# A change to a kernel

A Trainium2 kernel in raw Bass. Each change is traced through the code before it is run; then its result is given, and at the end why.

## The inputs

From the reference program:

~~~python
D_MODEL = 1024
BATCH = 1
SEQ = 512
DEPTH = 1
CHUNK = 64
SGU_BLOCK = 128
D_A = 1024
A_GROUPS = 8
A_GROUP_DIM = D_A // A_GROUPS
D_B = 1024
POOL_WINDOWS = (2, 4, 8, 16)
B_GROUPS = len(POOL_WINDOWS)
B_GROUP_DIM = D_B // B_GROUPS
D_C = 1024
CONV_WIDTH = 3
N_BRANCH = 3
SPLIT_SIZES = (D_A, D_A, D_A, D_B, D_B, D_C, D_C, D_C, D_C, N_BRANCH * D_MODEL)
N_IN = sum(SPLIT_SIZES)
SPLIT_OFFSETS = tuple(int(o) for o in np.cumsum(SPLIT_SIZES)[:-1])
RMS_EPS = 1e-6
LN_EPS = 1e-5
DEPTH_2 = 2
N_EVEN = (DEPTH_2 + 1) // 2
N_ODD = DEPTH_2 // 2
EPS = 1e-6
W_A = 1024
S5_GROUP = 16
S5_GROUPS = W_A // S5_GROUP
S5_STATE = 64
S5_DT_MIN = 1e-3
S5_DT_MAX = 1e-1
W_B = 1024
CONV_K = 31
EV_INNER = W_A + W_B
EV_IN = 2 * W_A + 3 * W_B
GLA_HEADS = 4
GLA_DV = 2048
GLA_DK = GLA_DV // 2
GLA_HK = GLA_DK // GLA_HEADS
GLA_HV = GLA_DV // GLA_HEADS
GLA_LOWRANK = 16
GLA_TAU = 16.0
GLA_CHUNK = 64
OD_IN = 2 * GLA_DK + 2 * GLA_DV + GLA_LOWRANK
_drawn_inputs = setup_inputs
def setup_inputs(seed=0):
    out = dict(first_inputs(seed))
    for name, value in second_inputs(seed + 1).items():
        if name != "x":
            out[name + "_2"] = value
    return out
def setup_inputs(seed=0):
    import zlib
    import numpy as np
    out = dict(_drawn_inputs(seed))
    spreads = {}
    factors = {'sgu_ln_g': 4.017,
     'sgu_ln_b': 8.0,
     'sgu_b': 3.22,
     'pool_b': 8.0,
     'conv_b': 8.0,
     's5_lambda_re_2': 200.0,
     's5_b_glu_2': 8.0,
     'conv_ln_b_2': 3.204,
     's5_lambda_im_2': 28.376,
     's5_log_dt_2': 30.528,
     's5_b_re_2': 38.88,
     's5_b_im_2': 39.656,
     's5_c_re_2': 39.024,
     's5_c_im_2': 38.84}
    for name, (base, spread) in spreads.items():
        noise = np.random.default_rng([zlib.crc32(name.encode()), seed]).standard_normal(out[name].shape)
        drawn = base * np.exp(spread * noise) if base else spread * noise
        out[name] = __import__('jax').numpy.asarray(drawn.astype(out[name].dtype))
    for name, factor in factors.items():
        out[name] = (out[name] * factor).astype(out[name].dtype)
    return out
~~~

## The kernel

This version passes the check below. Parts that the changes do not touch are left out, as marked.

~~~python
from contextlib import ExitStack
import numpy as np
import concourse.bass as bass
from concourse import mybir
F32 = mybir.dt.float32
F32R = mybir.dt.float32r
U32 = mybir.dt.uint32
ALU = mybir.AluOpType
ACT = mybir.ActivationFunctionType
P = 128
SEQ = 512
D = 1024
KT = D // P
# ... lines 14 to 27 left out
T4 = 4
NCH = SEQ // T4
# ... lines 30 to 33 left out
PAIRS = D // (2 * S5_GROUP)
# ... lines 35 to 52 left out
def _add(name, chunks=0, side=0, a=0, d=0, lo=None):
    JOBS.append((name, chunks, side, a, d, lo))
def _section(name, a=0, d=0, chunks=4):
    for u in range(2):
        _add(f"{name}.{u}", chunks, 0, a, d)
_add("params", side=1, a=3)
_add("h_t.0", side=4, lo=("h", 4))
_add("h_t.1", side=4, lo=("h", 8))
_section("a_v", a=4)
_add("c_t", side=1, a=2)
_section("a_u", a=4)
_section("a_z", a=4)
for _i in range(4):
    _add(f"w_t.{_i}", side=1, a=2, d=2)
_add("sgu_t", side=1, a=2)
_section("g0", a=4)
for _i in range(2):
    _add(f"k.{_i}", side=1, a=4)
for _i in range(2):
    _add(f"sgu.{_i}", side=1, d=4)
# ... lines 73 to 75 left out
for _i in range(2):
    _add(f"pool.{_i}", side=1, d=4)
# ... lines 78 to 85 left out
_section("w_out", d=4)
_add("u_t.0", side=4, lo=("h", 20))
_add("u_t.1", side=4, lo=("h", 24))
_add("b_val.0", 4, 0, 4)
_add("b_gate.0", 4, 0, 4)
_section("a_in", a=4)
for _u in range(2):
    _add(f"s5_t.{_u}", side=1, a=4)
for _i in range(4):
    _add(f"s5_z.{_i}", side=1, a=4)
_add("b_val.1", 4, 0, 4)
_add("b_gate.1", 4, 0, 4)
# ... lines 98 to 106 stand in the diff
_add("var", a=1)
_add("ev_a.1", 4, 0, 4)
_section("pw", d=4)
_section("ev_b", d=4)
_add("u2_t.0", side=4, lo=("h", 44))
_add("u2_t.1", side=4, lo=("h", 48))
_add("lr", a=1)
NAMES = [j[0] for j in JOBS]
def _sum(column, upto):
    return sum(j[column] for j in JOBS[:upto])
def chunks_before(name):
# ... lines 118 to 120 left out
def side_after(name, k=0):
    i = NAMES.index(name)
    return _sum(2, i) + (k if k else JOBS[i][2])
def act_after(name, k=0):
    i = NAMES.index(name)
    return _sum(3, i) + (k if k else JOBS[i][3])
# ... lines 127 to 140 left out
    before = 16 * (N_STATIC // RING) + 32
    return h * 80 + before + {V_AT: 16, R_AT: 32, QK_AT: 48 if last else 64, QK_AT + 4: 80}[at]
W_IN = {n: i * D for i, n in enumerate(
    ["a_u", "a_v", "a_z", "b_p", "b_z", "c_h", "c_b", "c_c", "c_z", "g0", "g1", "g2"])}
EV_IN = {n: i * D for i, n in enumerate(["a_in", "a_z2", "b_val", "b_gate", "b_z2"])}
# ... lines 146 to 148 left out
    def inc(self, instruction):
        instruction.then_inc(self.sem, 1)
        self.n += 1
        return self.n
    def wait(self, n=None):
        self.eng.wait_ge(self.sem, self.base + (self.n if n is None else n))
def three_branch_s5_gla_kernel(nc, a, out):
    ctx = ExitStack()
    with ctx:
# ... lines 158 to 165 left out
        for name, size in (("WR", 16384), ("WH", 16384), ("WL", 16384), ("HH", 16384), ("HL", 16384),
                           ("YH", 16384), ("YL", 16384), ("R1", 17344), ("R2", 16384), ("R3", 16384),
                           ("R4", 16384), ("R5", 16384), ("R6", 8192), ("ident", 512), ("PRM", 4 * 8 * N_VEC),
# ... lines 169 to 171 left out
        def put(name, where, shape, dt=F32, skip=0):
            return nc.alloc_sbuf_tensor_at(name, [P, *shape], dt, offset=at[where] + skip, align_bytes=4)
# ... lines 174 to 176 left out
        HH = put("HH", "HH", [KT, SEQ], F32R)
        HL = put("HL", "HL", [KT, SEQ], F32R)
        YH = put("YH", "YH", [KT, SEQ], F32R)
        YL = put("YL", "YL", [KT, SEQ], F32R)
# ... lines 181 to 183 left out
        XN0 = put("XN0", "R1", [TT, D])
        V = put("V", "R1", [TT, D])
        CH = put("CH", "R1", [KT, PPAD + SEQ])
        U = put("U", "R2", [KT, SEQ])
        X = put("X", "R3", [TT, D])
        WIN = put("WIN", "R3", [3, PPAD + SEQ])
        M = put("M", "R4", [KT, SEQ])
        XN1 = put("XN1", "R4", [TT, D])
        G = put("G", "R5", [KT, SEQ])
        LNROWS = put("LNROWS", "R5", [2, D])
        SGW = put("SGW", "R5", [SGU_GROUPS, P], skip=8192)
        SGWT = put("SGWT", "R6", [SGU_GROUPS, P])
        SGB = put("SGB", "R6", [SGU_GROUPS, P], skip=4096)
        PW = put("PW", "R6", [4, 2, 256])
        FROW = put("FROW", "R6", [D])
        PR = put("PR", "R6", [3, P])
        GRE = put("GRE", "YH", [PAIRS, 5, S5_GROUP])
        GNI = put("GNI", "YH", [PAIRS, 5, S5_GROUP], skip=10240)
        TM = put("TM", "YH", [PAIRS, 64], skip=20480)
        CRAW = put("CRAW", "YH", [2, 4, P], skip=28672)
        KS = put("KS", "YH", [PAIRS // 2, T4, S5_GROUP], skip=28672)
        WST = put("WST", "R4", [2, PAIRS, T4, S5_GROUP])
        BRAW = put("BRAW", "R5", [2, PAIRS, S5_GROUP], skip=12288)
        WTS = put("WTS", "R3", [2, PAIRS, 64])
        PT = put("PT", "R3", [2, PAIRS, S5_GROUP])
        DT2 = put("DT2", "R3", [PAIRS, 64], skip=4096)
        LS = put("LS", "R6", [20, PAIRS], skip=1536)
        LAM = put("LAM", "LAM", [3, PAIRS])
        DCOL = put("DCOL", "SMALL", [PAIRS])
        INVC = put("INVC", "SMALL", [PPAD], skip=128)
        MJ = put("MJ", "SMALL", [4], skip=192)
        MJ8 = put("MJ8", "SMALL", [2, 4], skip=208)
        ST1 = put("ST1", "SMALL", [2, PAIRS])
        ST2 = put("ST2", "PRM", [2, PAIRS])
        STAT = put("STAT", "SMALL", [4, 4], skip=272)
        BNA = put("BNA", "SMALL", [4, 2], skip=336)
        EPS = put("EPS", "SMALL", [2], skip=368)
        BNS = put("BNS", "R6", [TT, 2, 6])
        CP = put("CP", "R1", [KT, CPAD + SEQ])
        UT = put("UT", "R2", [PAIRS, NCH])
# ... lines 224 to 230 stand in the diff
        BZ = put("BZ", "R5", [KT, SEQ])
        XN2 = put("XN2", "R5", [TT, D])
        MU = put("MU", "R6", [SEQ])
        RS = put("RS", "R6", [SEQ])
        ONES = put("ONES", "R6", [P], skip=2048)
        GLUV = put("GLUV", "R6", [2, NC], skip=4096)
        GATEV = put("GATEV", "R4", [2, NC])
        SQ = put("SQ", "R3", [KT, SEQ])
        TAB = put("TAB", "R6", [2, PAIRS, SEG_CH])
        LAM64 = put("LAM64", "R6", [3, PAIRS], skip=4096)
        Q0 = put("Q0", "R6", [2, PAIRS, SEG_CH // 2], skip=4608)
        SEG1 = put("SEG1", "R5", [2, PAIRS, SEG])
        SEG2 = put("SEG2", "R5", [2, PAIRS, SEG], skip=2048)
        SEGV = put("SEGV", "R5", [2, 2, PAIRS - PP, SEG], skip=4096)
# ... lines 245 to 251 stand in the diff
        BC = put("BC", "R1", [2, SEQ], skip=8192)
        ET = put("ET", "R1", [2, SEQ], skip=12288)
        LWR = put("LWR", "R4", [KT, LOWRANK], skip=8192)
        LWH = put("LWH", "R4", [KT, P], F32R)
        LWL = put("LWL", "R4", [KT, P], F32R, skip=4096)
        QD = put("QD", "R4", [2, SEQ])
        KE = put("KE", "R4", [2, SEQ], skip=4096)
        KD1 = put("KD1", "R4", [2, TT, CHUNK], skip=8192)
        KTK = put("KTK", "R4", [TT, 2, P], skip=12288)
        PROW1 = put("PROW1", "R4", [D])
        V2 = put("V2", "R5", [TT, HV])
        RR = put("RR", "R5", [4, SEQ], skip=8192)
        ATS = put("ATS", "R6", [TT, P])
        CMASK = put("CMASK", "R6", [P], skip=2048)
        SMASK = put("SMASK", "R6", [2 * SEQ], skip=2560)
        GU = put("GU", "R6", [HK], skip=6656)
# ... lines 268 to 270 left out
        OH = put("OH", "YH", [4, SEQ], F32R)
        OL = put("OL", "YH", [4, SEQ], F32R, skip=8192)
        ST = put("ST", "YL", [2, 2, HV])
        ON = put("ON", "YL", [TT, HV], skip=8192)
        KX = put("KX", "YL", [2, SEQ], skip=8192)
        QX = put("QX", "YL", [2, SEQ], skip=12288)
        PS = ctx.enter_context(nc.psum_tensor("PS", [P, 8, NC], F32))
        def bank(name, m):
            return PS[:, 4 * (NAMES.index(name) % 2) + m, :]
# ... lines 280 to 282 left out
        d_x1 = nc.dram_tensor("d_x1", [SEQ, D], F32, kind="Internal").ap()
        w_loaded = [sem(f"w_loaded{i}") for i in range(RING)]
        w_hi, w_lo, weights_used = sem("w_hi"), sem("w_lo"), sem("weights_used")
        banks_act, banks_dve, side_done = sem("banks_act"), sem("banks_dve"), sem("side_done")
        act_seq, dve_seq, pool_seq = sem("act_seq"), sem("dve_seq"), sem("pool_seq")
        h_hi, h_lo, y_hi, y_lo = sem("h_hi"), sem("h_lo"), sem("y_hi"), sem("y_lo")
# ... lines 289 to 311 left out
        carried, fixed_pool, fixed_dve = sem("carried"), sem("fixed_pool"), sem("fixed_dve")
# ... lines 313 to 330 left out
        def col(name, kt, n=1):
# ... lines 332 to 335 left out
        def correction(b, ri, q, slot):
            seg = S[:, :, FB * b:FB * b + FB, :].rearrange("p r g (s j) -> p r g s j", j=SEG_CH)
            shape = [P, FB, SEG - 1, SEG_CH - 1]
            return (FIX[:, slot], seg[:, ri, :, 1:SEG, 0:SEG_CH - 1],
                    TAB[:, q, FB * b:FB * b + FB, 0:SEG_CH - 1].unsqueeze(2).to_broadcast(shape),
                    seg[:, ri ^ q, :, 0:SEG - 1, SEG_CH - 1:SEG_CH].to_broadcast(shape),
                    ALU.subtract if (ri, q) == (0, 1) else ALU.add)
# ... lines 343 to 346 left out
        def _(sp):
# ... lines 348 to 353 left out
            for name, n in rows:
                src = a[name][0] if name == "conv_w" else a[name]
                sp.dma_start(PR[r0:r0 + 8 * n, 0, :], src.rearrange("k (r p) -> (k r) p", p=P)).then_inc(prm_in, 16)
# ... lines 357 to 361 left out
            def halves_out(dst, src, which):
                for g in range(2):
                    half = slice(64 * g, 64 * g + 64)
                    sp.dma_start(dst[half, :, half], src(half)).then_inc(which, 16)
            def chunk(n, src, first=False):
# ... lines 367 to 369 left out
                sp.dma_start(WR[:, slot, :, :], src.rearrange("(k p) n -> p k n", p=P)).then_inc(w_loaded[slot], 16)
            def c_tables():
                for i, name in enumerate(("s5_c_re_2", "s5_c_im_2")):
                    src = a[name][0].rearrange("(t r g) p n -> r g p t n", r=8, g=2)
                    for r in range(8):
                        for g in range(2):
                            sp.dma_start(CRAW[16 * r:16 * r + 16, i, :, 64 * g:64 * g + 64], src[r, g]).then_inc(c_in, 16)
            def unit(name, src, col0):
                for q in range(4):
                    chunk(chunks_before(name) + q, src[q * 2 * P:(q + 1) * 2 * P, col0:col0 + NC])
            def section(name, src, col0, rows=D):
                n0 = chunks_before(name + ".0")
                per = rows // (2 * P)
                if n0 < RING:
                    for u in range(2):
                        if u:
                            c_tables()
                        for q in range(per):
                            chunk(n0 + u * per + q, src[q * 2 * P:(q + 1) * 2 * P, col0 + u * NC:col0 + (u + 1) * NC])
                    return
                with sp.Fori(0, 2) as u:
                    for q in range(per):
                        slot = q % RING
                        sp.wait_ge(w_lo, u * per + (n0 + q - RING + 1))
                        sp.dma_start(WR[:, slot, :, :],
                                     src[q * 2 * P:(q + 1) * 2 * P, bass.ds(u * NC + col0, NC)]
# ... lines 396 to 410 left out
            sp.wait_ge(banks_act, act_after("w_t.3"))
# ... lines 412 to 417 left out
            sp.wait_ge(side_done, side_after("sgu.1"))
# ... lines 419 to 427 left out
            sp.wait_ge(side_done, side_after("pool.1"))
            sp.dma_start(FROW[:, :], a["final_g"].rearrange("(o n) -> o n", o=1).broadcast_to([P, D])).then_inc(frow_in, 16)
# ... lines 430 to 445 left out
            unit("b_val.1", ev_in, EV_IN["b_val"] + NC)
            unit("b_gate.1", ev_in, EV_IN["b_gate"] + NC)
            sp.wait_ge(side_done, side_after("s5_z.3"))
            def vt_in_half(i):
                sp.dma_start(VT[i][:, :, :, :].rearrange("p r g n -> p r (g n)"),
                             d_g[:, :, 16 * i:16 * i + 16, :].rearrange("p r g n -> p r (g n)")).then_inc(vt_in, 16)
            def t6_in_half(i):
                sp.dma_start(T6[i][:, :, :].rearrange("p g n -> p (g n)"),
                             d_tm[:, 16 * i:16 * i + 16, :].rearrange("p g n -> p (g n)")).then_inc(t6_in, 16)
            vt_in_half(0)
            t6_in_half(0)
# ... lines 457 to 467 stand in the diff
            sp.wait_ge(sq_used, KT)
            sp.dma_start(X1[:, :, :], tokens(d_x1)).then_inc(x1_in, 16)
            sp.wait_ge(ya_final, 8)
            sp.dma_start(LWR[:, :, :], a["od_w_in_2"][0][:, 6 * D:6 * D + LOWRANK].rearrange("(k p) n -> p k n", p=P)).then_inc(lw_in, 16)
            section("pw", a["conv_w_pw_2"][0], 0)
            section("ev_b", ev_out[D:2 * D, :], 0)
            sp.wait_ge(weights_used, used_after("pw.1"))
            sp.dma_start(PROW0[:, :], a["norm_post_2"][0:1, :].broadcast_to([P, D])).then_inc(prow0_in, 16)
            od_in, od_out = a["od_w_in_2"][0], a["od_w_out_2"][0]
            def head_chunk(n, j, pieces):
                sp.wait_ge(w_lo, n + (j - RING + 1))
                for c0, width, src in pieces:
                    sp.dma_start(WR[:, j % RING, :, c0:c0 + width],
                                 src.rearrange("(k p) n -> p k n", p=P)).then_inc(w_loaded[j % RING], 16)
# ... lines 482 to 509 left out
            sp.dma_start(PROW1[:, :], a["norm_post_2"][1:2, :].broadcast_to([P, D])).then_inc(prow1_in, 16)
# ... lines 511 to 515 left out
        def _(pool):
# ... lines 517 to 542 left out
            for g in range(2):
                for j in range(T4):
# ... lines 545 to 557 left out
            ts(l[K], l[K], ROUND, -1.0, ALU.subtract, ALU.mult)
# ... lines 559 to 580 left out
            tt(l[F1], l[T1], l[T2], ALU.subtract)
# ... lines 582 to 589 left out
            def cmul(ore, oim, xre, xim, yre, yim, signs=(ALU.subtract, ALU.add)):
# ... lines 591 to 605 left out
            tt(l[T1], l[T1], l[T2], ALU.subtract)
# ... lines 607 to 610 left out
            tt(LAM[:, 0, :], l[T2], l[DEN], ALU.subtract)
            ts(LAM[:, 1, :], l[IM], 2.0, None, ALU.mult, ALU.bypass)
            ts(LAM[:, 2, :], l[IM], -2.0, None, ALU.mult, ALU.bypass)
            pool.wait_ge(banks_act, act_after("c_t"))
            for k in range(4):
                cmul(GRE[:, :, k + 1, :], GNI[:, :, k + 1, :], GRE[:, :, k, :], GNI[:, :, k, :],
                     wide(l[LR_]), wide(l[LI_]), signs=(ALU.add, ALU.subtract))
# ... lines 618 to 631 left out
            pool.wait_ge(side_done, side_after("w_t.3"))
            for ri in range(2):
                pool.tensor_copy(WST[:, ri, :, 0:T4 - 1, :],
                                 WST[:, ri, :, T4 - 1:T4, :].to_broadcast([P, PAIRS, T4 - 1, S5_GROUP])).then_inc(pool_rep, 1)
            pool.wait_ge(side_done, side_after("sgu.1"))
# ... lines 637 to 649 left out
            while n < SEG_CH:
# ... lines 651 to 653 left out
                for i, (y0, y1, op) in enumerate(((by[0], by[1], ALU.subtract), (by[1], by[0], ALU.add))):
# ... lines 655 to 662 left out
            pool.wait_ge(banks_act, act_after("s5_z.3"))
# ... lines 664 to 697 left out
            for n, (b, ri) in enumerate(FIX_POOL):
                for q in range(2):
# ... lines 700 to 703 left out
                    if q and n in (FIX_HALF - 1, len(FIX_POOL) - 1):
                        o.then_inc(fixed_pool, 1)
                        pool.wait_ge(fixed_pool, 1 + (n > FIX_HALF))
# ... lines 707 to 725 left out
        def _(act):
# ... lines 727 to 734 left out
            def split(count=4):
                for n in range(state["chunk"], min(state["chunk"] + count, N_STATIC)):
# ... lines 737 to 739 left out
                    act.activation(WH[:, n % RING, :, :], WR[:, n % RING, :, :], ACT.Copy).then_inc(w_hi, 1)
                state["chunk"] = min(state["chunk"] + count, N_STATIC)
            def rms_tile(x, t, junk, sq, std):
                act.activation(junk, x, ACT.Square, accum_out=STAT[:, 0, t:t + 1]).then_inc(sq, 1)
                act.wait_ge(sq, t + 1)
                act.activation(STAT[:, 1, t:t + 1], STAT[:, 0, t:t + 1], ACT.Sqrt, scale=1.0 / D, bias=EPS[:, 0:1]).then_inc(std, 1)
            def turned(job, kt0, vec, before=None):
                for m in range(4):
                    act.wait_ge(side_done, side_after(job, m + 1))
                    act.activation(HH[:, kt0 + m, :], bank(job, m), ACT.Copy, scale=col(vec, kt0 + m)).then_inc(h_hi, 1)
            def hsplit(n, j0, count, value):
                for j in range(j0, j0 + count):
                    act.wait_ge(w_loaded[j % RING], value)
                    act.wait_ge(weights_used, n + (j - RING + 1))
                    act.activation(WH[:, j % RING, :, :], WR[:, j % RING, :, :], ACT.Copy).then_inc(w_hi, 1)
            def evac(job, outs, func, waits=None, inc=banks_act, **kw):
                act.wait_ge(weights_used if job in UNITS else side_done,
                            used_after(job) if job in UNITS else side_after(job))
                for m, o in enumerate(outs):
                    if waits:
                        waits(m)
                    extra = {k: v(m) for k, v in kw.items()}
                    act.activation(o, bank(job, m), func, **extra).then_inc(inc, 1)
            def via_tmp(job, func, to=TMP, **kw):
                act.wait_ge(weights_used, used_after(job))
                for m in range(4):
# ... lines 766 to 768 left out
                    act.activation(to[:, state["hi"] % 2, :], bank(job, m), func, **extra).then_inc(banks_act, 1)
                    state["hi"] += 1
            def y_halves(ready, count, src, kts):
                for kt in kts:
                    act.wait_ge(ready, count(kt))
                    act.activation(YH[:, kt, :], src(kt), ACT.Copy).then_inc(y_hi, 1)
# ... lines 775 to 778 left out
            act.wait_ge(side_done, side_after("params"))
            for i, n in enumerate((116, 128, 120)):
                act.activation(PRM[:, 128 * i:128 * i + n], bank("params", i)[:, 0:n], ACT.Copy).then_inc(banks_act, 1)
            act.wait_ge(banks_act, act_after("params"))
# ... lines 783 to 786 left out
            for i, name in enumerate(("sgu_ln_g", "sgu_ln_b")):
                act.dma_start(LNROWS[:, i, :], a[name].broadcast_to([P, D])).then_inc(ln_in, 16)
            act.dma_start(SGW[:, :, :], a["sgu_w"][0].rearrange("g i j -> i g j")).then_inc(sg_in, 16)
            act.dma_start(SGB[:, :, :].rearrange("p g i -> p (g i)"),
                          a["sgu_b"].rearrange("o g i -> o (g i)").broadcast_to([P, D])).then_inc(bs_in, 16)
# ... lines 792 to 797 left out
            def v_free(m):
                act.wait_ge(side_done, side_after("h_t.1"))
            split()
            evac("a_v.0", [V[:, m, 0:NC] for m in range(4)], ACT.Gelu_apprx_tanh, waits=v_free)
            split()
            evac("a_v.1", [V[:, m, NC:D] for m in range(4)], ACT.Gelu_apprx_tanh)
            act.wait_ge(side_done, side_after("c_t"))
            act.activation(GRE[:, :, 0, :], bank("c_t", 0).rearrange("p (r q) -> p r q", q=S5_GROUP), ACT.Copy).then_inc(banks_act, 1)
            act.activation(GNI[:, :, 0, :], bank("c_t", 1).rearrange("p (r q) -> p r q", q=S5_GROUP), ACT.Copy,
                           scale=-1.0).then_inc(banks_act, 1)
            split()
            evac("a_u.0", [U[:, m, :] for m in range(4)], ACT.Gelu_apprx_tanh)
            split()
            evac("a_u.1", [U[:, 4 + m, :] for m in range(4)], ACT.Gelu_apprx_tanh)
# ... lines 812 to 815 left out
            via_tmp("a_z.0", ACT.Silu)
            split()
            via_tmp("a_z.1", ACT.Silu)
            act.wait_ge(pool_t, 1)
            for i in range(4):
                act.wait_ge(side_done, side_after(f"w_t.{i}"))
                for ri in range(2):
                    act.activation(WTS[0:64, ri, 8 * i:8 * i + 8, :],
                                   bank(f"w_t.{i}", 2 * ri)[0:64, :].rearrange("p (r n) -> p r n", r=8),
                                   ACT.Copy).then_inc(banks_act, 1)
            for m in range(2):
                if not m:
                    act.wait_ge(side_done, side_after("sgu_t"))
                act.activation(SGWT[:, 4 * m:4 * m + 4, :], bank("sgu_t", m).rearrange("p (g i) -> p g i", g=4),
                               ACT.Copy).then_inc(banks_act, 1)
            split()
            act.wait_ge(v_done, 4)
            evac("g0.0", [G[:, m, :] for m in range(4)], ACT.Sigmoid)
            split()
            evac("g0.1", [G[:, 4 + m, :] for m in range(4)], ACT.Sigmoid)
            for i in range(2):
                act.wait_ge(side_done, side_after(f"k.{i}"))
                if i:
                    act.wait_ge(lagged, 1)
                for m in range(4):
                    half, r0 = slice(64 * (m % 2), 64 * (m % 2) + 64), 8 * (m // 2)
                    act.activation(KS[half, r0:r0 + 8, :, :], bank(f"k.{i}", m)[half, :].rearrange("p (r l q) -> p r l q", r=8, l=T4),
                                   ACT.Copy).then_inc(banks_act, 1)
# ... lines 844 to 847 left out
            evac("b_p.0", [CH[:, m, PPAD:] for m in range(4)], ACT.Copy)
            split()
            evac("b_p.1", [CH[:, 4 + m, PPAD:] for m in range(4)], ACT.Copy)
# ... lines 851 to 854 left out
            evac("b_z.0", [CH[:, m, PPAD:] for m in range(4)], ACT.Silu)
            split()
            evac("b_z.1", [CH[:, 4 + m, PPAD:] for m in range(4)], ACT.Silu)
# ... lines 858 to 861 left out
            evac("g1.0", [G[:, m, :] for m in range(4)], ACT.Sigmoid)
            split()
            evac("g1.1", [G[:, 4 + m, :] for m in range(4)], ACT.Sigmoid)
            split()
            act.wait_ge(y_lo, 16)
            evac("c_h.0", [CH[:, m, PPAD:] for m in range(4)], ACT.Copy)
            split()
            evac("c_h.1", [CH[:, 4 + m, PPAD:] for m in range(4)], ACT.Copy)
# ... lines 870 to 875 left out
            evac("g2.0", [G[:, m, :] for m in range(4)], ACT.Sigmoid)
            split()
            evac("g2.1", [G[:, 4 + m, :] for m in range(4)], ACT.Sigmoid)
# ... lines 879 to 883 left out
            via_tmp("c_z.0", ACT.Silu)
            y_halves(tmp_free, lambda kt: 8 + kt + 1, lambda kt: U[:, kt, :], range(4))
            split()
            via_tmp("c_z.1", ACT.Silu)
# ... lines 888 to 890 left out
            for u in range(2):
                for kt in range(4 * u, 4 * u + 4):
                    act.wait_ge(m_acc, 8 + kt + 1)
                    act.activation(HH[:, kt, :], M[:, kt, :], ACT.Copy).then_inc(h_hi, 1)
# ... lines 895 to 909 left out
            evac("b_val.0", [CP[:, m, CPAD:] for m in range(4)], ACT.Copy)
            split()
            via_tmp("b_gate.0", ACT.Sigmoid, GATEV)
            for u in range(2):
# ... lines 914 to 917 left out
                for j in range(T4):
                    act.activation(AS[:, u, :, j, :], bank(f"a_in.{u}", j).rearrange("p (g q) -> p g q", q=S5_GROUP),
                                   ACT.Copy).then_inc(banks_act, 1)
            for u in range(2):
                evac(f"s5_t.{u}", [UT[:, 16 * u + 4 * m:16 * u + 4 * m + 4, :].rearrange("p r c -> p (r c)")
                                   for m in range(4)], ACT.Copy)
            for i in range(4):
                act.wait_ge(side_done, side_after(f"s5_z.{i}"))
                for m in range(4):
                    r0 = 8 * i + 4 * (m % 2)
                    act.activation(S[:, m // 2, r0:r0 + 4, 1:NCH],
                                   bank(f"s5_z.{i}", m).rearrange("p (r c) -> p r c", c=NCH)[:, :, 0:NCH - 1],
                                   ACT.Copy).then_inc(banks_act, 1)
            split()
            evac("b_val.1", [CP[:, 4 + m, CPAD:] for m in range(4)], ACT.Copy)
            split()
            via_tmp("b_gate.1", ACT.Sigmoid, GATEV)
            split()
            act.wait_ge(tmp_free, 24)
            evac("a_z2.0", [AZ[:, m, :] for m in range(4)], ACT.Silu)
            split()
            evac("a_z2.1", [AZ[:, 4 + m, :] for m in range(4)], ACT.Silu)
            split()
# ... lines 941 to 951 stand in the diff
                                   ACT.Gelu_apprx_tanh).then_inc(banks_act, 1)
# ... lines 953 to 960 stand in the diff
                    act.activation(HH[:, kt, :], YA[:, kt, :], ACT.Copy).then_inc(h_hi, 1)
            split()
            via_tmp("glu.0", ACT.Sigmoid, GLUV, bias=lambda m: col("b_glu", m))
            split()
            ya_halves(range(4))
            via_tmp("glu.1", ACT.Sigmoid, GLUV, bias=lambda m: col("b_glu", 4 + m))
            ya_halves(range(4, 8))
            for kt in range(KT):
                act.wait_ge(z_cent, kt + 1)
                act.activation(SQ[:, kt, :], CP[:, kt, CPAD:], ACT.Square).then_inc(z_sq, 1)
            split()
            act.wait_ge(h_lo, 32)
            evac("ev_a.0", [YO[:, m, 0:NC] for m in range(4)], ACT.Copy)
            act.wait_ge(sq_used, KT)
            act.activation(RS[:, :], bank("var", 0), ACT.Sqrt, bias=EPS[:, 0:1]).then_inc(banks_act, 1)
            for kt in range(KT):
                act.wait_ge(z_norm, kt + 1)
                act.activation(CP[:, kt, CPAD:], CP[:, kt, CPAD:], ACT.Silu, scale=col("ln_g2", kt),
                               bias=col("ln_b2", kt)).then_inc(z_act, 1)
                act.wait_ge(z_act, kt + 1)
                act.activation(YH[:, kt, :], CP[:, kt, CPAD:], ACT.Copy).then_inc(y_hi, 1)
            split()
            evac("ev_a.1", [YO[:, m, NC:D] for m in range(4)], ACT.Copy)
            split()
            for u in range(2):
                if u:
                    split()
                for m in range(4):
                    kt = 4 * u + m
                    act.wait_ge(banks_dve, dve_after(f"pw.{u}", m + 1))
                    act.activation(HH[:, kt, :], BZ[:, kt, :], ACT.Copy).then_inc(h_hi, 1)
# ... lines 992 to 1008 left out
            act.activation(LWH[:, :, 0:LOWRANK], LWR[:, :, :], ACT.Copy).then_inc(lw_hi, 1)
            act.wait_ge(gla_consts, 1)
            act.wait_ge(lr_out, 1)
            act.activation(LR[0:LOWRANK, :], PS[0:LOWRANK, 0, :], ACT.Copy).then_inc(banks_act, 1)
            A, B = [PS[:, m, :] for m in range(4)], [PS[:, 4 + m, :] for m in range(4)]
            def qk_out(n, banks):
                act.wait_ge(weights_used, n)
                for m in range(4):
                    act.activation(QK[:, m, :], banks[m], ACT.Copy).then_inc(qk_copied, 1)
            qk_out(N_STATIC + 4, B)
            junk = [KE[:, 0, :], KE[:, 1, :], QD[:, 0, :], QD[:, 1, :]]
            def head(h, last):
# ... lines 1021 to 1043 left out
                for m in range(4):
                    act.activation(V2[:, m, :], A[m], ACT.Copy).then_inc(v_copied, 1)
                seq.inc(act.activation(STAT[:, 2, 0:1], EPS[:, 0:1], ACT.Silu))
                hsplit(n, QK_AT, 3, loaded(h, QK_AT, last))
                act.wait_ge(weights_used, n + 8)
                for m in range(4):
                    act.activation(RR[:, m, :], B[m], ACT.Silu).then_inc(r_copied, 1)
                act.wait_ge(kt_out, h + 1)
                for m in range(2):
                    act.activation(KTK[:, 2 * m:2 * m + 2, :, :].rearrange("p t k n -> p (t k n)"),
                                   A[m], ACT.Copy).then_inc(kt_copied, 1)
# ... lines 1055 to 1064 left out
                for m in range(4):
                    act.wait_ge(o_f, h * 4 + (m + 1))
                    act.activation(OH[:, m, :], RR[:, m, :], ACT.Copy).then_inc(o_hi, 1)
# ... lines 1068 to 1077 left out
        def _(dve):
            seq = Order(dve, dve_seq)
            state = {"chunk": 0, "via": 0}
            def split(count=4):
                for n in range(state["chunk"], min(state["chunk"] + count, N_STATIC)):
                    s = n % RING
                    dve.wait_ge(w_hi, n + 1)
                    dve.tensor_tensor(WL[:, s, :, :], WR[:, s, :, :], WH[:, s, :, :].bitcast(F32),
                                      ALU.subtract).then_inc(w_lo, 1)
                state["chunk"] = min(state["chunk"] + count, N_STATIC)
            def done(job):
                dve.wait_ge(weights_used if job in UNITS else side_done,
                            used_after(job) if job in UNITS else side_after(job))
# ... lines 1091 to 1101 left out
            def turned(job, kt0, vec, version):
                for m in range(4):
                    kt = kt0 + m
                    dve.wait_ge(h_hi, 8 * version + kt + 1)
                    dve.scalar_tensor_tensor(HL[:, kt, :], bank(job, m), col(vec, kt), HH[:, kt, :].bitcast(F32),
                                             ALU.mult, ALU.subtract).then_inc(h_lo, 1)
            def hsplit(n, j0, count):
                for j in range(j0, j0 + count):
                    s = j % RING
                    dve.wait_ge(w_hi, n + (j + 1))
                    dve.tensor_tensor(WL[:, s, :, :], WR[:, s, :, :], WH[:, s, :, :].bitcast(F32),
                                      ALU.subtract).then_inc(w_lo, 1)
            def y_low(version, src, kts):
                for kt in kts:
                    dve.wait_ge(y_hi, 8 * version + kt + 1)
                    dve.tensor_tensor(YL[:, kt, :], src(kt), YH[:, kt, :].bitcast(F32), ALU.subtract).then_inc(y_lo, 1)
            def h_low(version, src, kts):
                for kt in kts:
                    dve.wait_ge(h_hi, 8 * version + kt + 1)
                    dve.tensor_tensor(HL[:, kt, :], src(kt), HH[:, kt, :].bitcast(F32), ALU.subtract).then_inc(h_lo, 1)
            def times_tmp(dsts, src=TMP):
                for i, (job, m, d) in enumerate(dsts):
                    dve.wait_ge(banks_act, act_after(job, m + 1))
                    dve.tensor_tensor(d, d, src[:, state["via"] % 2, :], ALU.mult).then_inc(tmp_free, 1)
# ... lines 1126 to 1130 left out
            dve.wait_ge(banks_act, act_after("params"))
# ... lines 1132 to 1140 left out
            for t in range(TT):
                dve.wait_ge(banks_act, act_after("a_v.1", t + 1))
# ... lines 1143 to 1150 left out
            n = [seq.inc(dve.tensor_scalar(V[:, t, :], V[:, t, :], BNA[:, t, 0:1], STAT[:, 3, t:t + 1],
                                           ALU.subtract, ALU.mult)) for t in range(TT)]
# ... lines 1153 to 1171 left out
            for i in range(2):
                dve.wait_ge(banks_act, act_after(f"k.{i}"))
                tm = TM[:, 16 * i:16 * i + 16, :].rearrange("p r (t q) -> p r t q", q=S5_GROUP)
                for lag in range(T4):
                    if lag:
                        seq.wait()
                    for t in range(lag, T4):
                        o = dve.scalar_tensor_tensor(tm[:, :, t, :], KS[:, :, lag, :], MJ[:, t - lag:t - lag + 1],
                                                     tm[:, :, t, :], ALU.mult, ALU.add)
                        if lag == T4 - 1:
# ... lines 1182 to 1203 left out
            def windows(k):
                w = POOL_WINDOWS[k]
                for kt in (2 * k, 2 * k + 1):
                    dve.wait_ge(banks_act, act_after(f"b_p.{kt // 4}", kt % 4 + 1))
                    src, step = CH[:, kt, :], 1
                    slot = 0
                    while step < w:
                        seq.inc(dve.tensor_tensor(WIN[:, slot, PPAD:], src[:, PPAD:], src[:, PPAD - step:PPAD - step + SEQ], ALU.add))
                        src, slot, step = WIN[:, slot, :], slot ^ 1, 2 * step
                        seq.wait()
                    seq.inc(dve.tensor_tensor(WIN[:, 2, PPAD:PPAD + w], src[:, PPAD:PPAD + w], INVC[:, 0:w], ALU.mult))
                    seq.inc(dve.scalar_tensor_tensor(U[:, kt, w:], src[:, PPAD + w:], 1.0 / w, CH[:, kt, PPAD + w:],
                                                     ALU.mult, ALU.subtract))
                    seq.wait()
                    o = dve.tensor_tensor(U[:, kt, 0:w], WIN[:, 2, PPAD:PPAD + w], CH[:, kt, PPAD:PPAD + w], ALU.subtract)
# ... lines 1219 to 1236 left out
            for i in range(2):
                done(f"pool.{i}")
                for m in range(4):
# ... lines 1240 to 1245 left out
                    if m == 0:
                        dve.wait_ge(banks_act, act_after(f"b_z.{i}"))
# ... lines 1248 to 1266 left out
            dve.wait_ge(banks_act, act_after("g1.1"))
# ... lines 1268 to 1271 left out
            for u in range(2):
                split()
                done(f"c_c.{u}")
                dve.wait_ge(banks_act, act_after(f"c_h.{u}"))
# ... lines 1276 to 1278 left out
                dve.wait_ge(side_done, side_after("pool.1"))
# ... lines 1280 to 1305 left out
            dve.wait_ge(banks_act, act_after("g2.1"))
# ... lines 1307 to 1316 left out
            for t in range(TT):
                tile_done("w_out.1", t, 0)
                dve.tensor_tensor(X[:, t, NC:D], bank("w_out.1", t), X[:, t, NC:D], ALU.add).then_inc(banks_dve, 1)
# ... lines 1320 to 1342 left out
            def step_ops():
# ... lines 1344 to 1347 left out
                dve.wait_ge(banks_act, act_after("s5_z.3"))
# ... lines 1349 to 1375 left out
            def convolve(n, steps=None):
                for kt, k, s in todo[conv["i"]:conv["i"] + n]:
                    w = PRM[:, 8 * (VEC_CONV + k) + kt:8 * (VEC_CONV + k) + kt + 1]
                    if k == 0:
                        if kt >= 2:
                            dve.wait_ge(conv_done, kt - 1)
                        conv[s] = seq.inc(dve.tensor_scalar(TMP[:, s, :], CP[:, kt, 0:SEQ], w, col("conv_b_2", kt), ALU.mult, ALU.add))
                    else:
                        seq.wait(conv[s])
                        last = k == CONV_K - 1
                        o = dve.scalar_tensor_tensor(CP[:, kt, CPAD:] if last else TMP[:, s, :], CP[:, kt, k:k + SEQ], w,
                                                     TMP[:, s, :], ALU.mult, ALU.add)
                        if last:
                            o.then_inc(conv_done, 1)
                        else:
                            conv[s] = seq.inc(o)
                    conv["i"] += 1
                    if steps:
                        next(steps, None)
            dve.wait_ge(tmp_free, 20)
            dve.wait_ge(m_acc, 16)
            def split_convolve(n, steps=None):
                for q in range(4):
                    convolve(n // 4, steps)
# ... lines 1400 to 1402 left out
            convolve(44)
# ... lines 1404 to 1413 left out
            dve.wait_ge(carried, 1)
            for n, (b, ri) in enumerate(FIX_DVE):
                for q in range(2):
                    fix, into, by, end, op = correction(b, ri, q, 1)
                    seq.wait()
                    seq.inc(dve.tensor_tensor(fix, by, end, ALU.mult))
                    seq.wait()
                    o = dve.tensor_tensor(into, into, fix, op)
                    if q and n in (FIX_HALF - 1, len(FIX_DVE) - 1):
                        o.then_inc(fixed_dve, 1)
                        dve.wait_ge(fixed_dve, 1 + (n > FIX_HALF))
# ... lines 1425 to 1440 stand in the diff
            convolve(len(todo))
            for u in range(2):
                if u:
                    split()
                    h_low(3, lambda kt: YA[:, kt, :], range(4))
                times_tmp([(f"glu.{u}", m, YA[:, 4 * u + m, :]) for m in range(4)], GLUV)
                for m in range(4):
                    dve.wait_ge(tmp_free, 24 + 4 * u + m + 1)
                    kt = 4 * u + m
                    if kt == 0:
                        dve.wait_ge(banks_act, act_after("a_z2.1"))
                    dve.tensor_tensor(YA[:, kt, :], YA[:, kt, :], AZ[:, kt, :], ALU.mult).then_inc(ya_final, 1)
            h_low(3, lambda kt: YA[:, kt, :], range(4, 8))
# ... lines 1454 to 1457 left out
            for kt in range(KT):
                dve.tensor_tensor(CP[:, kt, CPAD:], CP[:, kt, CPAD:], MU[:, :], ALU.subtract).then_inc(z_cent, 1)
            split()
            dve.wait_ge(banks_act, act_after("var"))
# ... lines 1462 to 1469 left out
            for u in range(2):
# ... lines 1471 to 1473 left out
                if u == 0:
                    dve.wait_ge(banks_act, act_after("b_z2.1"))
                for m in range(4):
                    kt = 4 * u + m
                    dve.scalar_tensor_tensor(BZ[:, kt, :], bank(f"pw.{u}", m), col("b_pw", kt), BZ[:, kt, :],
                                             ALU.add, ALU.mult).then_inc(banks_dve, 1)
                h_low(4, lambda kt: BZ[:, kt, :], range(4 * u, 4 * u + 4))
# ... lines 1481 to 1484 left out
            dve.wait_ge(banks_act, act_after("ev_a.1"))
# ... lines 1486 to 1494 left out
            for t in range(TT):
                tile_done("ev_b.1", t, TT - 1)
                dve.tensor_tensor(YO[:, t, NC:D], bank("ev_b.1", t), YO[:, t, NC:D], ALU.add).then_inc(banks_dve, 1)
# ... lines 1498 to 1512 left out
            dve.tensor_tensor(LWL[:, :, 0:LOWRANK], LWR[:, :, :], LWH[:, :, 0:LOWRANK].bitcast(F32), ALU.subtract).then_inc(lw_lo, 1)
# ... lines 1514 to 1519 left out
            def head(h, last):
# ... lines 1521 to 1523 left out
                for m in range(2):
                    dve.wait_ge(e_abs, h * 2 + (m + 1))
                    dve.scalar_tensor_tensor(ET[:, m, :], B[m], 0.0, ET[:, m, :], ALU.min, ALU.subtract).then_inc(g_read, 1)
# ... lines 1527 to 1536 left out
                dve.tensor_tensor(KX[:, :, :].rearrange("p k (c t) -> p (k c) t", t=CHUNK),
                                  b4[:, :, CHUNK - 1:CHUNK].to_broadcast([P, 2 * GCH, CHUNK]), b4, ALU.subtract).then_inc(g_scan, 1)
# ... lines 1539 to 1600 left out
                for m in range(4):
                    dve.wait_ge(o_hi, h * 4 + (m + 1))
                    dve.tensor_tensor(OL[:, m, :], RR[:, m, :], OH[:, m, :].bitcast(F32), ALU.subtract).then_inc(o_lo, 1)
# ... lines 1604 to 1627 left out
        def _(pe):
            state = {"n": 0}
            def free(name, skip=True):
# ... lines 1631 to 1634 left out
                if _sum(3, i - 1):
                    pe.wait_ge(banks_act, _sum(3, i - 1))
                if _sum(4, i - 1):
                    pe.wait_ge(banks_dve, _sum(4, i - 1))
                if prev[5]:
                    pe.wait_ge(h_lo if prev[5][0] == "h" else y_lo, prev[5][1])
# ... lines 1641 to 1679 left out
            def strided(x, m):
                return x.rearrange("p (c j) -> p j c", j=T4)[:, m, :]
            def acts_of(hi, lo):
                return lambda kt: (hi[:, kt, :], lo[:, kt, :])
            def ready(s, version):
                return lambda kt: pe.wait_ge(s, 8 * version + min(kt, 7) + 1)
            H, Y = acts_of(HH, HL), acts_of(YH, YL)
# ... lines 1687 to 1692 left out
            def run(names, acts, r):
# ... lines 1694 to 1700 left out
                for p in prev:
                    if p:
                        pe.wait_ge(h_lo if p[0] == "h" else y_lo, p[1])
                with pe.Fori(0, len(names)) as s:
                    for u in range(2):
                        if need[u][0]:
                            pe.wait_ge(banks_act, s * da + need[u][0])
# ... lines 1708 to 1711 left out
            def turn(job, srcs, sem_=None):
                free(job)
                for m, four in enumerate(srcs):
                    for t, (src, wait) in enumerate(four):
                        if wait:
                            wait()
                        mm = pe.transpose(bank(job, m)[:, t * P:(t + 1) * P], src, ident[:, :])
                    mm.then_inc(side_done, 1)
            def turn_tokens(job, x, kt0, s):
                turn(job, [[(x[:, t, (kt0 + m) * P:(kt0 + m + 1) * P], lambda t=t: pe.wait_ge(s, t + 1)) for t in range(TT)]
# ... lines 1722 to 1726 left out
            mm.then_inc(side_done, 1)
# ... lines 1728 to 1735 left out
            mm.then_inc(side_done, 1)
# ... lines 1737 to 1739 left out
            for i in range(4):
# ... lines 1741 to 1748 left out
                mm.then_inc(side_done, 1)
# ... lines 1750 to 1753 left out
            mm.then_inc(side_done, 1)
# ... lines 1755 to 1757 left out
            for i in range(2):
                free(f"k.{i}")
                for r in range(8):
                    for m in range(4):
                        oc, g = 2 * i + m // 2, m % 2
                        pr, half = 8 * oc + r, slice(64 * g, 64 * g + 64)
                        for ri, lags in enumerate((GRE, GNI)):
                            mm = pe.matmul(bank(f"k.{i}", m)[half, r * 64:(r + 1) * 64],
                                           WST[half, ri, pr, :, :].rearrange("p j q -> p (j q)"),
                                           lags[half, pr, 0:T4, :].rearrange("p l q -> p (l q)"),
                                           start=(ri == 0), stop=(ri == 1))
                mm.then_inc(side_done, 1)
            pe.wait_ge(v_done, 4)
            for i in range(2):
                free(f"sgu.{i}")
                if i == 0:
                    pe.wait_ge(banks_act, act_after("sgu_t"))
# ... lines 1775 to 1779 left out
                mm.then_inc(side_done, 1)
            section("b_p", H, ready(h_lo, 0))
            section("w_a", Y, ready(y_lo, 0))
            section("b_z", H, ready(h_lo, 0))
            pe.wait_ge(pw_in, 16)
            for i in range(2):
# ... lines 1786 to 1793 left out
                mm.then_inc(side_done, 1)
            section("g1", H, ready(h_lo, 0))
            section("c_h", H, ready(h_lo, 0))
            section("w_b", Y, ready(y_lo, 1))
# ... lines 1798 to 1801 left out
            section("w_c", Y, ready(y_lo, 2))
# ... lines 1803 to 1808 left out
            for u in range(2):
                pe.wait_ge(banks_act, act_after(f"a_in.{u}"))
# ... lines 1811 to 1816 left out
                mm.then_inc(side_done, 1)
            pe.wait_ge(wt_in, 32)
            for i in range(4):
                free(f"s5_z.{i}")
                pe.wait_ge(banks_act, act_after("s5_t.0" if i < 2 else "s5_t.1"))
# ... lines 1822 to 1826 left out
                mm.then_inc(side_done, 1)
            section("b_val", H, ready(h_lo, 2), units=(1,))
            section("b_gate", H, ready(h_lo, 2), units=(1,))
            section("a_z2", H, ready(h_lo, 2))
            section("b_z2", H, ready(h_lo, 2))
            for i in range(2):
                free(f"s5_y.{i}")
                pe.wait_ge(fixed_pool, i + 1)
                pe.wait_ge(fixed_dve, i + 1)
                pe.wait_ge(t6_in, 16 * (i + 1))
                pe.wait_ge(vt_in, 16 * (i + 1))
                for r in range(PAIRS // 2):
                    pr = 16 * i + r
                    o = bank(f"s5_y.{i}", r // 4)[:, (r % 4) * P:(r % 4 + 1) * P]
# ... lines 1841 to 1850 stand in the diff
            free("mean")
            for kt in range(KT):
                mm = pe.matmul(bank("mean", 0), ONES[:, :], CP[:, kt, CPAD:], start=(kt == 0), stop=(kt == KT - 1))
            mm.then_inc(side_done, 1)
            section("ev_a", H, ready(h_lo, 3), rows=True, units=(0,))
            free("var")
            for kt in range(KT):
                pe.wait_ge(z_sq, kt + 1)
                mm = pe.matmul(bank("var", 0), ONES[:, :], SQ[:, kt, :], start=(kt == 0), stop=(kt == KT - 1))
                mm.then_inc(sq_used, 1)
            section("ev_a", H, ready(h_lo, 3), rows=True, units=(1,))
            section("pw", Y, ready(y_lo, 4))
# ... lines 1863 to 1871 left out
            for kt in range(KT):
                for i, (wi, ai) in enumerate(halves):
                    mm = pe.matmul(A[0], (LWH, LWL)[wi][:, kt, :], (HH, HL)[ai][:, kt, :],
# ... lines 1875 to 1877 left out
            pe.wait_ge(banks_act, act_after("lr"))
# ... lines 1879 to 1949 left out
def kernel(**inputs):
# ... lines 1951 to 1960 left out
    out = nc.dram_tensor("out_0_dram", (1, SEQ, D), _mybir.dt.float32, kind="ExternalOutput").ap()
# ... lines 1962 to 1964 left out
~~~

## The check

Each version is built for the chip and then run in the instruction-level simulator with its race detector on. The run must end, and the outputs must be finite and agree with the reference within bounds. A version can fail by a data race, a semaphore race, a deadlock, NaN or inf, wrong values, a read of memory that it has not written, or a refusal by the build. The simulator fills memory that was never written with NaN and refuses most reads of bytes that still belong to an earlier tile.

## Change 1, to the kernel above

~~~diff
--- before.py
+++ after.py
@@ -98,9 +98,9 @@
 _section("a_z2", a=4)
 _section("b_z2", a=4)
 for _i in range(2):
-    _add(f"s5_y.{_i}", side=1, a=4)
+    _add(f"s5_y.{_i}", side=4, a=4)
 for _i in range(2):
-    _add(f"y_t.{_i}", side=4, lo=("y", 8 * 3 + 4 * (_i + 1)))
+    _add(f"y_t.{_i}", side=4, a=4, lo=("y", 8 * 3 + 4 * (_i + 1)))
 _section("glu", a=4)
 _add("mean", side=1, d=1)
 _add("ev_a.0", 4, 0, 4)
@@ -224,7 +224,7 @@
         YA = put("YA", "R2", [KT, SEQ])
         WT = [put("WT_re", "R3", [PAIRS, P]), put("WT_im", "R5", [PAIRS, P])]
         VT = [put("VT_0", "R3", [2, PAIRS // 2, P]), put("VT_1", "HL", [2, PAIRS // 2, P])]
-        T6 = [put("T6_0", "R5", [PAIRS // 2, P], skip=8192), put("T6_1", "R6", [PAIRS // 2, P])]
+        T6 = [put("T6_0", "R5", [PAIRS // 2, P], skip=8192), put("T6_1", "HH", [PAIRS // 2, P])]
         X1 = put("X1", "R3", [TT, D])
         AS = put("AS", "R4", [2, 32, T4, S5_GROUP])
         AZ = put("AZ", "R4", [KT, SEQ])
@@ -245,7 +245,7 @@
         FIX = put("FIX", "R6", [2, FB, SEG - 1, SEG_CH - 1], skip=4608)
         PROW0 = put("PROW0", "YL", [D])
         S = put("S", "YH", [2, PAIRS, NCH])
-        YT = put("YT", "HH", [T4, D])
+        YT = put("YT", "R3", [T4, D])
         YO = put("YO", "R2", [TT, D])
         YO2 = put("YO2", "R2", [TT, D])
         QK = put("QK", "R1", [4, SEQ])
@@ -457,11 +457,9 @@
             section("a_z2", ev_in, EV_IN["a_z2"])
             section("b_z2", ev_in, EV_IN["b_z2"])
             unit("glu.0", a["s5_w_glu_2"][0], 0)
-            sp.wait_ge(fixed_pool, 2)
-            sp.wait_ge(fixed_dve, 2)
-            t6_in_half(1)
             sp.wait_ge(weights_used, used_after("b_z2.1"))
             vt_in_half(1)
+            t6_in_half(1)
             unit("glu.1", a["s5_w_glu_2"][0], NC)
             ev_out = a["ev_w_out_2"][0]
             section("ev_a", ev_out[0:D, :], 0)
@@ -941,11 +939,12 @@
             split()
             act.wait_ge(carried, 1)
             evac("b_z2.0", [BZ[:, m, :] for m in range(4)], ACT.Silu)
-            act.wait_ge(side_done, side_after("s5_y.0"))
-            evac("b_z2.1", [BZ[:, 4 + m, :] for m in range(4)], ACT.Silu)
+            for m in range(4):
+                act.wait_ge(side_done, side_after("s5_y.0", m + 1))
+                act.activation(BZ[:, 4 + m, :], bank("b_z2.1", m), ACT.Silu).then_inc(banks_act, 1)
             for i in range(2):
-                act.wait_ge(side_done, side_after(f"s5_y.{i}"))
-                for m in range(4):
+                for m in range(4):
+                    act.wait_ge(side_done, side_after(f"s5_y.{i}", m + 1) if i else side_after("s5_y.0"))
                     kt = 4 * i + m
                     dst = YT[:, :, kt * P:(kt + 1) * P].rearrange("c t (x q) -> c x t q", q=S5_GROUP)
                     act.activation(dst, bank(f"s5_y.{i}", m).rearrange("p (x t q) -> p x t q", x=8, t=T4),
@@ -953,8 +952,9 @@
             for i in range(2):
                 for m in range(4):
                     act.wait_ge(side_done, side_after(f"y_t.{i}", m + 1))
-                    act.activation(YH[:, 4 * i + m, :].rearrange("p (c t) -> p t c", t=T4),
-                                   bank(f"y_t.{i}", m).rearrange("p (t c) -> p t c", t=T4), ACT.Copy).then_inc(y_hi, 1)
+                    src = bank(f"y_t.{i}", m).rearrange("p (t c) -> p t c", t=T4)
+                    act.activation(YH[:, 4 * i + m, :].rearrange("p (c t) -> p t c", t=T4), src, ACT.Copy).then_inc(y_hi, 1)
+                    act.activation(YA[:, 4 * i + m, :].rearrange("p (c t) -> p t c", t=T4), src, ACT.Copy).then_inc(banks_act, 1)
             def ya_halves(kts):
                 for kt in kts:
                     act.wait_ge(ya_final, kt + 1)
@@ -1425,16 +1425,14 @@
                     else:
                         seq.inc(o)
             split()
-            convolve(46)
+            convolve(34)
             for i in range(2):
                 for m in range(4):
                     kt = 4 * i + m
                     dve.wait_ge(y_hi, 24 + kt + 1)
                     src = bank(f"y_t.{i}", m).rearrange("p (t c) -> p t c", t=T4)
-                    seq.inc(dve.tensor_copy(YA[:, kt, :].rearrange("p (c t) -> p t c", t=T4), src))
                     dve.tensor_tensor(YL[:, kt, :].rearrange("p (c t) -> p t c", t=T4), src,
                                       YH[:, kt, :].bitcast(F32).rearrange("p (c t) -> p t c", t=T4), ALU.subtract).then_inc(y_lo, 1)
-            dve.wait_ge(side_done, side_after("s5_y.1"))
             dve.memset(ONES[:, :], 1.0 / D).then_inc(ones_in, 1)
             seq.wait()
             split_convolve(24)
@@ -1841,10 +1839,12 @@
                     pe.matmul(o, UT[:, pr, :], T6[i][:, r, :], start=True, stop=False)
                     pe.matmul(o, S[:, 0, pr, :], VT[i][:, 0, r, :], start=False, stop=False)
                     mm = pe.matmul(o, S[:, 1, pr, :], VT[i][:, 1, r, :], start=False, stop=True)
-                mm.then_inc(side_done, 1)
+                    if r % 4 == 3:
+                        mm.then_inc(side_done, 1)
             for i in range(2):
-                pe.wait_ge(banks_act, act_after("s5_y.1"))
-                turn(f"y_t.{i}", [[(YT[:, t, (4 * i + m) * P:(4 * i + m + 1) * P], None) for t in range(T4)] for m in range(4)])
+                turn(f"y_t.{i}", [[(YT[:, t, (4 * i + m) * P:(4 * i + m + 1) * P],
+                                    lambda m=m: pe.wait_ge(banks_act, act_after(f"s5_y.{i}", m + 1))) for t in range(T4)]
+                                  for m in range(4)])
             section("glu", Y, ready(y_lo, 3))
             pe.wait_ge(ones_in, 1)
             pe.wait_ge(conv_done, 8)
~~~

### Trace

1. Hunks in order.
 - JOBS: `s5_y.i` gets side 4, `y_t.i` gets a=4. This shifts every later `side_done` and `banks_act` target.
 - `T6_1` moves R6 to HH, and `YT` moves HH to R3.
 - SP drops its `fixed_pool`/`fixed_dve` waits and issues `t6_in_half(1)` after `vt_in_half(1)`.
 - ACT evacuates `b_z2.1` per bank behind `s5_y.0` counts, evacuates `s5_y.1` per bank, and now writes YA from the `y_t` banks.
 - DVE: `convolve(46)` becomes 34, the YA copy is gone, and the `s5_y.1` wait before the ONES memset is gone.
 - PE increments `side_done` at every `r % 4 == 3`, and `turn` waits per m.

2. Side counts. r runs 0..15, so increments fall at r = 3, 7, 11, 15: four per i, matching side=4. Bank r//4 is complete at each one. `side_after`, `act_after` and `free` sum JOBS, so the printed targets follow. ACT gives `banks_act` four increments per `y_t.i`, matching a=4. Hidden lines may hold other uses; the printed ones agree.

3. T6_1 in HH: 16*128*4 = 8192 bytes of 16384. Who still reads HH? PE does, for `a_z2` and `b_z2` with H. SP has `sp.wait_ge(weights_used, used_after("b_z2.1"))` before both DMAs, so those matmuls are finished. DVE's reads of HH for HL preceded the `h_lo` counts PE needed. The next HH writer is `ya_halves`, behind `ya_final`, which follows glu, then `y_t`, then `s5_y.1`. Neither side overlaps.

4. `t6_in` carries two DMAs, and PE waits for 16 and then 32. The Trainium skill's DMA page warns that two DMAs in flight on one semaphore can satisfy the lower wait early. Is the second more exposed than before? Formerly it followed `fixed_pool` 2 and `fixed_dve` 2, neither of which awaited half 0. Now it follows `b_z2.1`'s matmuls. No printed wait on half 0 precedes the second issue in either version. Both are on SP's queue, and half 0 is issued before the two whole sections. The change removes no wait on half 0.

5. Deadlock. `s5_y.1` needs `t6_in` 32 and `vt_in` 32. SP reaches both after `unit("glu.0")` and the `b_z2.1` count; `vt_in` already depended on those. PE reaches `b_z2.1` before `s5_y.0`, and the two-job rule makes `b_z2.1` wait for evacuations through `a_z2.1`. ACT's `b_z2.1` waits need `s5_y.0`, whose bank parity needs `b_z2.0` only; ACT issues that evacuation first. `s5_y.1` then needs `b_z2.1` evacuated, which needs only `s5_y.0`. There is no cycle.

6. BZ against T6_0. T6_0 lies at R5 bytes 8192..16383, T6_0[r] at 8192+512r. BZ[4+m] lies at 8192+2048m.
 - m=0: bytes 8192..10239 are r=0..3, released by increment 1.
 - m=2: bytes 12288..14335 are r=8..11, released by increment 3.
 - m=3: r=12..15, increment 4.

 The overlap matches exactly. ACT's explicit `weights_used` wait for `b_z2.1` is gone; the Trainium skill's TensorE page says matmuls complete in program order, so an `s5_y.0` increment covers them.

7. YT in R3: 4*1024*4 = 16384 bytes, the same range as VT_0. For i=0 ACT waits the whole of `side_after("s5_y.0")`, VT_0's last reader. For i=1, `s5_y.1` reads VT_1 (HL), T6_1 (HH), UT (R2) and S (YH and YL), none in R3. SQ later overwrites R3 after `z_cent`, which follows the mean and so every `y_t` transpose. All R3 accesses are ordered.

8. Turns. `y_t.0`, m=0: `free` demands acts through `s5_y.0`, then the lambda demands `act_after("s5_y.0", 1)`. `y_t.1`, m=3: `free` covers all of `s5_y.1`, and the lambda asks for its fourth increment. Columns (4i+m)*128 are exactly what ACT wrote at kt=4i+m. `m=m` is bound and i is used before the loop moves on. `y_t` starts after all of `s5_y.1` in PE order, so S, UT and T6_1 are no longer read.

9. ACT's YA write, R2, overlaps UT. It follows `side_after("y_t.i", m+1)`, hence the last `s5_y.1` matmul. First reader: `times_tmp` waits `act_after("glu.u", m+1)`, later on the same ACT counter than the YA increments. The shape is the same permutation as YH, the source is PSUM and the output fp32 SBUF, legal for ACT. Values equal the former DVE copy. YH and YL writes over S are likewise behind the turns.

10. Bank reuse after `y_t`. `glu.0` shares parity with `y_t.0`: its a=4 enters the sums, and `y_lo` is still waited through `prev`. So PE overwrites only after ACT's second read and DVE's read, as far as the printed part of `free` shows.

11. What about ACT and DVE on one `y_t` bank? ACT reads bank m for YH and increments `y_hi`, then reads it again for YA. DVE passes `y_hi >= 24+kt+1` and reads bank m for YL. Nothing orders ACT's second read against DVE's. Formerly ACT read once and DVE followed. The Trainium skill's PSUM page says that even two reads by different engines in one bank and quadrant collide on silicon. For kt=0, both read all 128 partitions of one bank at nearly the same time, a true hardware hazard. The bytes are not modified by either, so no ordinary read/write race exists; whether this simulator's detector counts read against read is not shown.

12. ONES at R6 2048..2559. T6_1 no longer lies there, so the dropped wait had that purpose. TAB in R6 starts at byte 0 and may cover these bytes; Pool reads it in corrections. DVE has waited `y_hi` 32, which implies `y_t.1`, then `s5_y.1`, then `fixed_pool` 2. DVE's own corrections were closed by `fixed_dve` 2. ONES is safe.

13. `convolve(34)`: the index runs on, and `convolve(len(todo))` takes the 12 deferred operations before glu is consumed. `conv_done` still reaches 8. `seq.wait()` after the memset now refers to the last convolution increment; YA no longer needs it.

14. Weighing: counts, overlaps and waits close. The riskiest new memory access is YT over VT_0, closed by `side_after("s5_y.0")`. The one open matter is step 11, a read/read bank overlap that would be B if the detector flags it. As neither access is a write, the forecast leans to a pass, with B the main alternative.

Verdict before the run: it passes the check (chance of passing: 64 in 100).

### Result

The version failed with a data race.

~~~text
PsumBankConflict: PSUM bank conflict (core 0): DVE READ(PS) and the earlier Activation READ(PS) both use PSUM bank 4, partitions 0-31, and nothing orders them: the earlier instruction is Activation instruction #434 and engine DVE is only synchronized with Activation instructions through #433.
Prior Instruction I-2861 : ACT Activation out=[dt.float32@YA_99_set:[[4096, 128], [1, 4], [4, 128]]] in=[dt.float32@PS_set+2048:[[4096, 128], [1, 512]], 0, 1, 0] func=ActivationFunctionType.Copy  update:S[banks_act]++1
Current Instruction I-5027 : DVE TensorTensor wait:S[y_hi]>=25 out=[dt.float32r@YL_55_set:[[4096, 128], [1, 4], [4, 128]]] in=[dt.float32@PS_set+2048:[[4096, 128], [1, 512]], dt.float32@YH_54_set:[[4096, 128], [1, 4], [4, 128]]] op=AluOpType.subtract  update:S[y_lo]++1
~~~

## Trying a fix

Step 11 found this. Activation #434 is the second read of bank 4, writing YA and incrementing `banks_act`; the DVE subtraction into YL waits only for `y_hi>=25`, set by #433. It needs the matching `banks_act` count for every `y_t.i` bank.

~~~diff
--- before.py
+++ after.py
@@ -1431,4 +1431,5 @@
                     kt = 4 * i + m
                     dve.wait_ge(y_hi, 24 + kt + 1)
+                    dve.wait_ge(banks_act, act_after(f"y_t.{i}", m + 1))
                     src = bank(f"y_t.{i}", m).rearrange("p (t c) -> p t c", t=T4)
                     dve.tensor_tensor(YL[:, kt, :].rearrange("p (c t) -> p t c", t=T4), src,
~~~

The added count is reached only by the YA copy from the same bank, so all eight DVE reads follow both ACT reads. ACT's loop waits for `side_done` alone, never for `y_lo`, so no printed cycle forms. `y_t` already has a=4, and no space or total moves. The remaining risk is a later fault that the first stop hid, such as the reuse by `glu` or `ONES` in R6; the printed orders look closed. Chance of passing: 86 in 100.

The patched version passed the check.

The run confirms that the added `banks_act` wait closes the reported conflict and that no later fault shows in the simulator; the patched version was not run on a chip. The patch cures the fault and keeps the whole change. It gives up only the overlap of ACT's YA read with DVE's read of the same bank, which the rule forbids. The one line covers all eight `y_t` banks.

## Why change 1 failed

The deciding rule is stated by the message and by the Trainium skill's PSUM page: two engines must not use one bank and quadrant at once, even when both only read. Before the change ACT read each `y_t` bank once, and DVE made both of its own reads behind that read's `y_hi`.

A chip would be exposed too: that page reports PSUM_COLLISION (status 1004) and mostly wrong data for overlapping ScalarE and VectorE reads. This kernel was not run on one.

The trace in hindsight. Step 11 found the exact pair, then discounted it: "whether this simulator's detector counts read against read is not shown". Step 14 followed with "As neither access is a write, the forecast leans to a pass". That treats a bank conflict as a byte race, although the page cited in step 11 includes reads against reads. The printed order settles that the reads are unordered on the first trip, kt = 0.

Step 4's two T6 halves counted on one `t6_in` remain in the patched version. The change did not create that.

To carry over. When a PSUM read moves to another engine, check that any two engines' accesses to the same bank and quadrant are ordered, one way or the other; two reads conflict as well. An increment on an earlier read does not cover a later read by the same engine.
